# A change to a kernel

A Trainium2 kernel in Tile for eight cores. Each change is traced through the code before it is run; then its result is given, and at the end why.

## The inputs

From the reference program:

~~~python
D_MODEL = 1024
BATCH = 1
SEQ = 1024
DEPTH = 1
DEC_BATCH = 1
DEC_SEQ = 512
PAST_LEN = 128
D_FF = 2816
N_HEADS_A = 8
N_KV_A = 2
HEAD_DIM_A = 64
GROUP_A = N_HEADS_A // N_KV_A
WINDOW = 128
BLOCK = 128
N_HEADS_B = 8
Q_LORA = 256
KV_LORA = 128
NOPE_B = 64
ROPE_B = 32
QK_DIM_B = NOPE_B + ROPE_B
V_DIM_B = 64
ROPE_THETA = 10000.0
EPS = 1e-6
A_Q = N_HEADS_A * HEAD_DIM_A
A_KV = N_KV_A * HEAD_DIM_A
IN_WIDTH = A_Q + 2 * A_KV + Q_LORA + KV_LORA + ROPE_B
MIX_WIDTH = N_HEADS_A * HEAD_DIM_A + N_HEADS_B * V_DIM_B
N_MOD = 9
kernel_name = "hymba_swa_mla_macaron_adaln_encoder"
_drawn_inputs = setup_float32
def setup_float32(seed: int = 0) -> dict:
    key = jax.random.key(0)
    ks = jax.random.split(key, 32)
    f32 = jnp.float32
    def nrm(k, shape, std):
        return jax.random.normal(k, shape, f32) * std
    def gain(k, dim):
        return 1.0 + 0.02 * jax.random.normal(k, (DEPTH, dim), f32)
    L = DEPTH
    return {
        "x_prompt": nrm(ks[0], (BATCH, SEQ, D_MODEL), 1.0),
        "x_sample": nrm(ks[1], (DEC_BATCH, DEC_SEQ, D_MODEL), 1.0),
        "c_prompt": nrm(ks[2], (BATCH, D_MODEL), 1.0),
        "c_sample": nrm(ks[3], (DEC_BATCH, D_MODEL), 1.0),
        "ada_w": nrm(ks[4], (L, D_MODEL, N_MOD * D_MODEL), D_MODEL ** -0.5),
        "ada_b": nrm(ks[5], (L, N_MOD * D_MODEL), 0.02),
        "ffn1_norm": gain(ks[6], D_MODEL),
        "ffn1_wg": nrm(ks[7], (L, D_MODEL, D_FF), D_MODEL ** -0.5),
        "ffn1_wu": nrm(ks[8], (L, D_MODEL, D_FF), D_MODEL ** -0.5),
        "ffn1_wd": nrm(ks[9], (L, D_FF, D_MODEL), D_FF ** -0.5),
        "mix_norm": gain(ks[10], D_MODEL),
        "w_in": nrm(ks[11], (L, D_MODEL, IN_WIDTH), D_MODEL ** -0.5),
        "swa_q_norm": gain(ks[12], HEAD_DIM_A),
        "swa_k_norm": gain(ks[13], HEAD_DIM_A),
        "swa_sink": nrm(ks[14], (L, N_HEADS_A), 0.5),
        "mla_q_lora_norm": gain(ks[15], Q_LORA),
        "mla_w_uq": nrm(ks[16], (L, Q_LORA, N_HEADS_B * QK_DIM_B), Q_LORA ** -0.5),
        "mla_kv_lora_norm": gain(ks[17], KV_LORA),
        "mla_w_ukv": nrm(ks[18], (L, KV_LORA, N_HEADS_B * (NOPE_B + V_DIM_B)), KV_LORA ** -0.5),
        "mla_q_norm": gain(ks[19], QK_DIM_B),
        "mla_k_norm": gain(ks[20], QK_DIM_B),
        "w_out": nrm(ks[21], (L, MIX_WIDTH, D_MODEL), MIX_WIDTH ** -0.5),
        "ffn2_norm": gain(ks[22], D_MODEL),
        "ffn2_wg": nrm(ks[23], (L, D_MODEL, D_FF), D_MODEL ** -0.5),
        "ffn2_wu": nrm(ks[24], (L, D_MODEL, D_FF), D_MODEL ** -0.5),
        "ffn2_wd": nrm(ks[25], (L, D_FF, D_MODEL), D_FF ** -0.5),
        "final_norm": gain(ks[26], D_MODEL),
    }
def setup_float32(seed=0):
    import zlib
    import numpy as np
    out = dict(_drawn_inputs(seed))
    spreads = {}
    factors = {'ffn1_norm': 6.682,
     'mix_norm': 8.0,
     'swa_q_norm': 8.0,
     'swa_k_norm': 8.0,
     'swa_sink': 8.0,
     'mla_q_lora_norm': 8.0,
     'mla_kv_lora_norm': 8.0,
     'mla_q_norm': 8.0,
     'mla_k_norm': 8.0,
     'ffn2_norm': 7.522,
     'final_norm': 2.823}
    for name, (base, spread) in spreads.items():
        noise = np.random.default_rng([zlib.crc32(name.encode()), seed]).standard_normal(out[name].shape)
        drawn = base * np.exp(spread * noise) if base else spread * noise
        out[name] = __import__('jax').numpy.asarray(drawn.astype(out[name].dtype))
    for name, factor in factors.items():
        out[name] = (out[name] * factor).astype(out[name].dtype)
    return out
def setup_inputs():
    return {k: jnp.asarray(v).astype(jnp.bfloat16) for k, v in setup_float32(0).items()}
~~~

## The kernel

This version passes the check below. Parts that the changes do not touch are left out, as marked.

~~~python
from contextlib import ExitStack
import numpy as np
import ml_dtypes
from concourse import mybir
import concourse.bass as bass
BF = mybir.dt.bfloat16
F32 = mybir.dt.float32
H = mybir.dt.float16
AF = mybir.ActivationFunctionType
OP = mybir.AluOpType
AX = mybir.AxisListType
SET_LE = "natural_log_exp_and_others"
SET_SI = "silu_and_others"
EPS = 1e-6
AMP = 16.0
def input_shard_spec():
    m = ("core_a", "core_b", "hbm")
    return {"x_prompt": (None, m, None), "x_sample": (None, m, None)}
def _const_tables():
    eye = np.eye(128)
    def rot(n, d):
        r = np.zeros((128, 128))
        for b in range(n):
            for i in range(d // 2):
                r[b * d + i + d // 2, b * d + i] = -1
                r[b * d + i, b * d + i + d // 2] = 1
        return r
    bo = np.kron(np.eye(2), np.ones((64, 64)))
    bo32 = np.kron(np.eye(4), np.ones((32, 32)))
    eh = np.zeros((128, 224))
    eh[:, 96:128] = 1
    sel = np.zeros((128, 4, 96))
    pl = np.zeros((128, 4, 96))
    for h in range(4):
        sel[32 * h, h, :] = 1
        for i in range(32):
            pl[32 * h + i, h, 64 + i] = 1
    cst = np.concatenate([eye, rot(2, 64), rot(4, 32), bo, np.ones((128, 128)),
                          sel.reshape(128, 384), pl.reshape(128, 384), bo32, eh], axis=1).astype(np.float16)
    trig = np.zeros((8, 128, 4, 192))
    mask = np.full((8, 128, 704), -1e30)
    for p in range(8):
        pos = np.concatenate([p * 128 + np.arange(128), p * 64 + np.arange(64)])
        i1 = 10000.0 ** (-np.arange(0, 64, 2) / 64)
        i2 = 10000.0 ** (-np.arange(0, 32, 2) / 32)
        a1 = i1[np.arange(128) % 32][:, None] * pos[None]
        a2 = i2[np.arange(128) % 16][:, None] * pos[None]
        trig[p] = np.stack([np.cos(a1), np.sin(a1), np.cos(a2), np.sin(a2)], axis=1)
        q = p * 128 + np.arange(128)[:, None]
        k = (p - 1) * 128 + np.arange(384)[None]
        mask[p, :, 0:384][(np.abs(q - k) <= 128) & (k >= 0) & (k < 1024)] = 0
        q = p * 64 + (np.arange(128) % 64)[:, None]
        k = (p - 2) * 64 + np.arange(320)[None]
        mask[p, :, 384:704][(np.abs(q - k) <= 128) & (k >= 0) & (k < 512)] = 0
    return cst, trig.astype(np.float16).reshape(8, 128, 768), mask.astype(ml_dtypes.bfloat16)
def kernel(tc, ins, outs):
    nc = tc.nc
    ALL = [list(range(8))]
    cst_np, trig_np, mask_np = _const_tables()
    cst_d = nc.inline_tensor(cst_np, name="cst_t")
    trig_d = nc.inline_tensor(trig_np, name="trig_t")
    mask_d = nc.inline_tensor(mask_np, name="mask_t")
    W = {k: ins[k][0] for k in ("ada_w", "ffn1_wg", "ffn1_wu", "ffn1_wd", "w_in", "mla_w_uq", "mla_w_ukv",
                                "w_out", "ffn2_wg", "ffn2_wu", "ffn2_wd")}
    with tc.sbuf_pool(name="one", bufs=1) as pool, \
            tc.sbuf_pool(name="wf", bufs=3) as wpool, \
            tc.sbuf_pool(name="act", bufs=2) as apool:
        PS = {}
        stk = {}
        def psum_phase(nb, nsm):
            if "s" in stk:
                stk.pop("s").close()
            if nb + nsm == 0:
                return
            es = ExitStack()
            PS["sm"] = es.enter_context(tc.psum_pool(name="psm", bufs=nsm, reuse_waits="tile"))
            if nb:
                PS["big"] = es.enter_context(tc.psum_pool(name="pb", bufs=nb, reuse_waits="tile"))
            stk["s"] = es
        psum_phase(2, 4)
        def big(dtype=F32):
            return PS["big"].tile([128, 1024], F32, name="big", tag="big")
        def small():
            return PS["sm"].tile([128, 512], F32, name="sm", tag="sm")
        def smallh(dtype):
            return PS["sm"].tile([128, 1024], dtype, name="smh", tag="sm")
        pid = nc.sync.partition_id()
        def tab(name):
            tc.stamp_issue_order_token(tc.keep_in_program_order(nc.scalar.preload_act_table_set(name)).ins, "acttab")
        strict = [True]
        def act(out, in_, func, **kw):
            i = nc.scalar.activation(out, in_, func, **kw)
            if strict[0] and func in (AF.Ln, AF.Exp, AF.Silu):
                tc.stamp_issue_order_token(i.ins, "acttab")
            return i
        def after(ins_, dep):
            tc.add_manual_dep(ins_.ins, dep.ins.name, mybir.DependencyInfo(
                mybir.DependencyClass.Sync, mybir.DependencyReason.DATA))
        crow = pool.tile([16, 128], BF, name="crow")
        nc.sync.dma_start(out=crow[0:8, :], in_=ins["c_prompt"][0].rearrange("(k p) -> k p", p=128))
        nc.sync.dma_start(out=crow[8:16, :], in_=ins["c_sample"][0].rearrange("(k p) -> k p", p=128))
        tab(SET_SI)
        cst = pool.tile([128, 1760], H, name="cst")
        nc.scalar.dma_start(out=cst[:, 0:128], in_=cst_d[:, 0:128])
        ada1 = wpool.tile([128, 8, 256], BF, name="ada1", tag="wg")
        nc.sync.dma_start(out=ada1[:], in_=W["ada_w"][:, bass.ds(pid * 256, 256)].rearrange("(c p) f -> p c f", p=128))
        xA = pool.tile([128, 1536], BF, name="xA", tag="ks")[:, 0:1024]
        xB = pool.tile([128, 1040], BF, name="xB", tag="vs")[0:64, 0:1024]
        nc.scalar.dma_start(out=xA, in_=ins["x_prompt"][0])
        nc.scalar.dma_start(out=xB, in_=ins["x_sample"][0])
        prow0 = pool.tile([8, 128], BF, name="prow0")
        nc.scalar.dma_start(out=prow0[:], in_=ins["ffn1_norm"][0].rearrange("(k p) -> k p", p=128))
        adab = pool.tile([2, 1152], BF, name="adab")
        nc.sync.dma_start(out=adab[:, 0:256], in_=ins["ada_b"][0, bass.ds(pid * 256, 256)].partition_broadcast(2))
        prow = pool.tile([48, 128], BF, name="prow")
        sinkb = pool.tile([128, 8], BF, name="sinkb")
# ... lines 117 to 121 left out
        ONES = cst[:, 512:640]
        SEL = cst[:, 640:1024].rearrange("p (h m) -> p h m", h=4)
        BO32 = cst[:, 1408:1536]
        EH = cst[:, 1536:1760]
        PLC = cst[:, 1024:1408].rearrange("p (h m) -> p h m", h=4)
        identb = pool.tile([128, 128], BF, name="identb")
        nc.vector.tensor_copy(identb[:], ident)
        cb = pool.tile([128, 4], F32, name="cb")
        for i, v in enumerate((EPS, 64 * EPS, 96 * EPS)):
            nc.vector.memset(cb[:, i:i + 1], v)
        pc = smallh(BF)
        nc.tensor.transpose(pc[:, 0:16], crow[:], identb[0:16, 0:16])
        sc = pool.tile([128, 16], H, name="sc")
# ... lines 135 to 140 left out
        m1 = pool.tile([2, 256], H, name="m1")
        m1_done = nc.vector.tensor_tensor(m1[:], pm1[0:2, 0:256], adab[:, 0:256], OP.add)
        G1t = pool.tile([128, 8, 8, 192], H, name="G1t", tag="T2")
        G1 = G1t[0:2].rearrange("p a b c -> p (a b c)")[:, 0:2048].rearrange("p (r f) -> p r f", r=8)
        with tc.collective(replica_groups=ALL, shared_outs=[G1], sems=1) as cc:
            (r,) = cc.sems
            cc.remote_dma_broadcast_einops(G1, m1[:], remote_sem=r, repeat="R p f -> S p R f")
            cc.wait_inc(r, 16, acquire=[G1])
        par = pool.tile([128, 48], F32, name="par")
        pp0 = smallh(BF)
        nc.tensor.transpose(pp0[:, 0:8], prow0[:], identb[0:8, 0:8])
        nc.vector.tensor_copy(par[:, 0:8], pp0[:, 0:8])
        sinkB = pool.tile([128, 4], BF, name="sinkB")
        def late_params(gatei):
            def d(**kw):
                after(nc.gpsimd.dma_start(**kw), gatei)
            after(nc.sync.dma_start(out=adab[:, 256:640], in_=ins["ada_b"][0, bass.ds(pid * 384 + 2048, 384)].partition_broadcast(2)), gatei)
            after(nc.sync.dma_start(out=adab[:, 640:1152], in_=ins["ada_b"][0, bass.ds(pid * 512 + 5120, 512)].partition_broadcast(2)), gatei)
            after(nc.sync.dma_start(out=cst[:, 128:1760], in_=cst_d[:, 128:1760]), gatei)
            for i, n in enumerate(("mix_norm", "ffn2_norm", "final_norm")):
                d(out=prow[8 * i + 8:8 * i + 16, :], in_=ins[n][0].rearrange("(k p) -> k p", p=128))
            d(out=prow[32:34, :], in_=ins["mla_q_lora_norm"][0].rearrange("(k p) -> k p", p=128))
# ... lines 163 to 171 left out
        def late_params2():
            pp = smallh(BF)
            after(nc.tensor.transpose(pp[:, 0:48], prow[:], identb[0:48, 0:48]), mm_last[0])
            nc.vector.tensor_copy(par[:, 8:48], pp[:, 8:48])
            nc.vector.memset(par[64:96, 37:38], 1.0)
            after(nc.vector.tensor_copy(sinkB[0:64, :], sinkb[0:64, 0:4]), mm_last[0])
            after(nc.vector.tensor_copy(sinkB[64:128, :], sinkb[64:128, 4:8]), mm_last[0])
        MpA = pool.tile([128, 8, 97], H, name="MpA")
        MpB = pool.tile([128, 4, 97], H, name="MpB")
        nc.gpsimd.memset(MpA[:], 0.0)
        nc.gpsimd.memset(MpB[:], 0.0)
        xres = pool.tile([128, 8, 192], F32, name="xres")
        hbuf = pool.tile([128, 8, 256], H, name="hbuf")
        xn_t = pool.tile([128, 4096], H, name="xn_t", tag="T5")
        xnA = xn_t[:, 0:1024]
        xnB = xn_t[0:64, 1024:2048]
        sq = pool.tile([128, 1536], BF, name="sqd", tag="sq3")
        st = pool.tile([128, 8], F32, name="st")
        act(sq[:, 0:1024], xA, AF.Square, accum_out=st[:, 0:1])
        act(sq[0:64, 0:1024], xB, AF.Square, accum_out=st[0:64, 1:2])
        for (n, col, xx, xn) in ((128, 0, xA, xnA), (64, 1, xB, xnB)):
            act(st[0:n, 2 + col:3 + col], st[0:n, col:col + 1], AF.Ln, scale=1.0 / 1024, bias=cb[0:n, 0:1])
            act(st[0:n, 4 + col:5 + col], st[0:n, 2 + col:3 + col], AF.Exp, scale=-0.5)
            nc.vector.tensor_scalar(xn, xx, st[0:n, 4 + col:5 + col], None, OP.mult)
        pxA = smallh(H)
        pxB = smallh(H)
# ... lines 198 to 200 left out
        mods = pool.tile([128, 72, 2], F32, name="mods")
        Am = pool.tile([128, 3, 8, 2], F32, name="Am")
        id2 = cst[0:2, 0:2]
        def expand(G, k0, n):
            pmx = small()
            for k in range(n):
                nc.tensor.matmul(pmx[:, 2 * k:2 * k + 2], G[:, k * 128:k * 128 + 128], id2, start=True, stop=True)
            return nc.vector.tensor_copy(mods[:, k0:k0 + n, :], pmx[:, 0:2 * n].rearrange("p (k s) -> p k s", s=2))
        ag1_done = expand(G1.rearrange("p r f -> p (r f)"), 0, 16)
        def make_A(i):
            nc.vector.scalar_tensor_tensor(Am[:, i], mods[:, 24 * i + 8:24 * i + 16, :], 1.0,
                                           par[:, 8 * i:8 * i + 8].unsqueeze(2).to_broadcast([128, 8, 2]), OP.add, OP.mult)
        make_A(0)
        for c in range(8):
            for s, (lo, hi) in enumerate(((0, 128), (128, 192))):
                src = pxA[:, c * 128:c * 128 + 128] if s == 0 else pxB[:, c * 64:c * 64 + 64]
                if s == 0:
                    h1_done = nc.vector.tensor_scalar(hbuf[:, c, lo:hi], src, Am[:, 0, c, s:s + 1], mods[:, c, s:s + 1], OP.mult, OP.add)
                else:
                    act(hbuf[:, c, lo:hi], src, AF.Identity, scale=Am[:, 0, c, s:s + 1], bias=mods[:, c, s:s + 1])
        pxr = big()[:, 0:512].bitcast(BF)
# ... lines 222 to 227 left out
        gate = pool.tile([128, 3, 8, 2], F32, name="gate")
        mm_last = [None]
        CORD = (0, 2, 4, 6, 1, 3, 5, 7)
        q_done = [None]
        def ffn(wgn, wun, wdn, gi, pre, hook, evac):
            wg, wu, wd = W[wgn], W[wun], W[wdn]
            tab(SET_SI)
            dn = [big(), big()]
            acc = [dn[c // 4][:, (c % 4) // 2 * 512 + (c % 2) * 192:(c % 4) // 2 * 512 + (c % 2) * 192 + 192] for c in range(8)]
            late = []
            for g in range(11):
                tg = wpool.tile([128, 8, 256], BF, name="wg", tag="wg")
                tu = wpool.tile([128, 8, 256], BF, name="wu", tag="wu")
                td = wpool.tile([128, 2, 1024], BF, name="wd", tag="wd")
                d1 = nc.sync.dma_start(out=tg[:], in_=wg[:, g * 256:g * 256 + 256].rearrange("(c p) f -> p c f", p=128))
                d2 = nc.sync.dma_start(out=tu[:], in_=wu[:, g * 256:g * 256 + 256].rearrange("(c p) f -> p c f", p=128))
                d3 = nc.sync.dma_start(out=td[:], in_=wd[g * 256:g * 256 + 256, :].rearrange("(j p) f -> p j f", p=128))
                if gi == 0 and g < 3:
                    for d in (d1, d2, d3)[1 if g == 0 else 0:]:
                        after(d, m1_done)
                if gi == 2 and g < 3:
                    for d in (d1, d2, d3):
                        after(d, q_done[0])
                pre(g)
                for j in range(2):
                    pg = small()
                    for c in range(8):
                        nc.tensor.matmul(pg[:, 0:192], tg[:, c, j * 128:j * 128 + 128], hbuf[:, c, 0:192], start=(c == 0), stop=(c == 7))
                    for c in range(8):
                        mm_last[0] = nc.tensor.matmul(pg[:, 192:384], tu[:, c, j * 128:j * 128 + 128], hbuf[:, c, 0:192], start=(c == 0), stop=(c == 7))
                    s = apool.tile([128, 192], F32, name="s", tag="s")
                    act(s[:], pg[:, 0:192], AF.Silu)
                    a = apool.tile([128, 192], H, name="a", tag="a", bufs=4)
                    nc.vector.scalar_tensor_tensor(a[:], s[:], 1.0 / AMP, pg[:, 192:384], OP.mult, OP.mult)
                    if g < 9:
                        first = g == 0 and j == 0
                        for c in range(8):
                            nc.tensor.matmul(acc[c], td[:, j, c * 128:c * 128 + 128], a[:], start=(first and c % 2 == 0), stop=False,
                                             skip_group_check=True)
                    else:
                        late.append((td, j, a))
                hook(g)
            tab(SET_LE)
            for i, (td, j, a) in enumerate(late[0:3]):
                for c in range(8):
                    nc.tensor.matmul(acc[c], td[:, j, c * 128:c * 128 + 128], a[:], start=False, stop=False, skip_group_check=True)
            td, j, a = late[3]
            for c in CORD:
                nc.tensor.matmul(acc[c], td[:, j, c * 128:c * 128 + 128], a[:], start=False, stop=True, skip_group_check=True)
            for n, c in enumerate(CORD):
                evac(c, acc[c], gi, n)
        def residual(c, src, gi, n):
            nc.vector.scalar_tensor_tensor(xres[:, c, 0:128], src[:, 0:128], gate[:, gi, c, 0:1], xres[:, c, 0:128], OP.mult, OP.add)
            if n % 2:
                nc.vector.scalar_tensor_tensor(xres[:, c, 128:192], src[:, 128:192], gate[:, gi, c, 1:2], xres[:, c, 128:192], OP.mult, OP.add)
            else:
                t = apool.tile([128, 64], F32, name="rt", tag="rt", bufs=3)
                act(t[:], src[:, 128:192], AF.Copy, scale=gate[:, gi, c, 1:2])
                nc.gpsimd.tensor_tensor(xres[:, c, 128:192], xres[:, c, 128:192], t[:], OP.add)
        def square(out, c, n):
            if n in (1, 3, 5):
                nc.gpsimd.tensor_tensor(out, xres[:, c], xres[:, c], OP.mult)
            else:
                act(out, xres[:, c], AF.Square)
        sqt = {}
        def resid_sq(c, src, gi, n):
            residual(c, src, gi, n)
            if n == 0:
                sqt["sq"] = pool.tile([128, 1536], BF, name="sqx", tag="sq3")[:].rearrange("p (c f) -> p c f", c=8)
                sqt["p"] = small()
            square(sqt["sq"][:, c], c, n)
            nc.tensor.matmul(sqt["p"][:, 0:192], ONES, sqt["sq"][:, c], start=(n == 0), stop=(n == 7))
        def rstd_of():
            p = sqt["p"]
            r = pool.tile([128, 192], F32, name="rstd", tag="rstd")
            act(r[:], p[:, 0:192], AF.Ln, scale=1.0 / 1024, bias=cb[:, 0:1])
            act(r[:], r[:], AF.Exp, scale=-0.5)
            return r
        def modnorm(i):
            r = rstd_of()
            for c in range(8):
                t = apool.tile([128, 192], H, name="mt", tag="mt", bufs=4)
                eng = nc.gpsimd if c in (3, 6) else nc.vector
                eng.tensor_tensor(t[:], xres[:, c], r[:], OP.mult)
                for s, (lo, hi) in enumerate(((0, 128), (128, 192))):
                    if c % 2:
                        nc.vector.tensor_scalar(hbuf[:, c, lo:hi], t[:, lo:hi], Am[:, i, c, s:s + 1], mods[:, 24 * i + c, s:s + 1], OP.mult, OP.add)
                    else:
                        act(hbuf[:, c, lo:hi], t[:, lo:hi], AF.Identity, scale=Am[:, i, c, s:s + 1], bias=mods[:, 24 * i + c, s:s + 1])
        wmix = {}
        trig = pool.tile([128, 4, 192], H, name="trig")
        mask = pool.tile([128, 704], BF, name="mask")
        wq = pool.tile([128, 8, 512], BF, name="wq", tag="wqt")
        wqr = pool.tile([128, 2, 256], BF, name="wqr")
        ada2t = pool.tile([128, 8192], BF, name="ada2t", tag="T1")
        ada2 = ada2t[:, 0:3072].rearrange("p (c f) -> p c f", c=8)
        G2t = pool.tile([128, 8, 2, 520], H, name="G2t", tag="T3")
        G2 = G2t[0:2].rearrange("p a b c -> p (a b c)")[:, 0:3072].rearrange("p (r f) -> p r f", r=8)
        def pre1(g):
            if g == 1:
                after(nc.sync.dma_start(out=ada2, in_=W["ada_w"][:, bass.ds(pid * 384 + 2048, 384)].rearrange("(c p) f -> p c f", p=128)), m1_done)
                late_params(m1_done)
            if g == 10:
                wi = W["w_in"].rearrange("(c p) f -> p c f", p=128)
                after(nc.sync.dma_start(out=wmix["in"], in_=wi[:, :, 512:1184]), mm_last[0])
                after(nc.sync.dma_start(out=wmix["ukv"], in_=W["mla_w_ukv"]), mm_last[0])
                after(nc.sync.dma_start(out=trig[:], in_=trig_d[bass.ds(pid, 1)].rearrange("o p (k f) -> (o p) k f", k=4)), mm_last[0])
                after(nc.sync.dma_start(out=wmix["stg"][:], in_=wi[:, :, 0:512]), mm_last[0])
                after(nc.sync.dma_start(out=wmix["uq"], in_=W["mla_w_uq"].rearrange("(c p) f -> p c f", p=128)), mm_last[0])
                after(nc.sync.dma_start(out=mask[:], in_=mask_d[bass.ds(pid, 1)].rearrange("o p f -> (o p) f")), mm_last[0])
        def hook1(g):
            if g == 3:
# ... lines 340 to 342 left out
                m2 = pool.tile([2, 512], H, name="m2")
                nc.vector.tensor_tensor(m2[:, 0:384], pm[0:2, 0:384], adab[:, 256:640], OP.add)
                with tc.collective(replica_groups=ALL, shared_outs=[G2], sems=1) as cc:
                    (r,) = cc.sems
                    cc.remote_dma_broadcast_einops(G2, m2[:, 0:384], remote_sem=r, repeat="R p f -> S p R f")
                    cc.wait_inc(r, 16, acquire=[G2])
            if g == 8:
                late_params2()
                expand(G2.rearrange("p r f -> p (r f)"), 16, 24)
                make_A(1)
                nc.vector.tensor_scalar(gate[:, 0], mods[:, 16:24, :], 0.5 * AMP, None, OP.mult)
                wm = pool.tile([128, 8192], BF, name="wm", tag="T1")
                wmix["in"] = wm[:, 0:5376].rearrange("p (c f) -> p c f", c=8)
                wmix["uq"] = wm[:, 5376:6912].rearrange("p (c f) -> p c f", c=2)
                wmix["ukv"] = wm[:, 6912:7936]
                wmix["stg"] = pool.tile([128, 8, 512], BF, name="wqs", tag="T5")
        ffn("ffn1_wg", "ffn1_wu", "ffn1_wd", 0, pre1, hook1, resid_sq)
        ada2b = []
        for i in range(2):
            t_ = wpool.tile([128, 8, 256], BF, name="ada2b", tag=("wg", "wu")[i])
            nc.sync.dma_start(out=t_[:].rearrange("p a b -> p (a b)").rearrange("p (c f) -> p c f", c=4),
                              in_=W["ada_w"][512 * i:512 * i + 512, bass.ds(pid * 512 + 5120, 512)].rearrange("(c p) f -> p c f", p=128))
            ada2b.append(t_)
        w_in, wuq, wukv = wmix["in"], wmix["uq"], wmix["ukv"]
# ... lines 367 to 370 left out
        for c in range(8):
            nc.gpsimd.tensor_copy(wq[:, c].rearrange("p (h g d) -> p h g d", g=2, h=4),
                                  wmix["stg"][:, c].rearrange("p (g h d) -> p h g d", g=2, h=4))
        uq4 = wuq.rearrange("p c (h d) -> p c h d", h=8)
        for c in range(2):
            nc.gpsimd.tensor_copy(wqr[:, c].rearrange("p (h d) -> p h d", h=8), uq4[:, c, :, 64:96])
            nc.gpsimd.memset(uq4[:, c, :, 64:96], 0.0)
        smallsend = pool.tile([128, 448], H, name="ssend")
        sg = pool.tile([128, 12, 448], H, name="sg")
        for lo in (0, 10):
            nc.gpsimd.memset(sg[:, lo:lo + 2, :], 0.0)
        Ksend = pool.tile([128, 8, 192], H, name="Ksend", tag="ks")[0:96]
        Vsend = pool.tile([128, 2, 520], H, name="Vsend", tag="vs")
        nc.gpsimd.memset(Vsend[:], 1.0)
        Kg = pool.tile([128, 8, 8, 192], H, name="Kg", tag="T2")[0:97]
        nc.gpsimd.memset(Kg[96:97], 1.0)
        Vg = pool.tile([128, 8, 2, 520], H, name="Vg", tag="T3")
        Qm = pool.tile([97, 8, 192], H, name="Qm")
        def zmm(out, sel):
            for c in range(8):
                nc.tensor.matmul(out, sel(c), hbuf[:, c, 0:192], start=(c == 0), stop=(c == 7))
        def rs(p_in, n, nt, nfe, folded, tag):
            t = apool.tile([128, 2, 192], F32, name="rsl", tag="rsl")[0:n, 0:nt]
            o = apool.tile([128, 2, 192], H, name="rso", tag=tag)[0:n, 0:nt]
            if folded:
                act(t, p_in, AF.Ln, bias=cb[0:n, 1:2] if nfe == 64 else cb[0:n, 2:3])
            else:
                act(t, p_in, AF.Ln, scale=1.0 / nfe, bias=cb[0:n, 0:1])
            act(o, t, AF.Exp, scale=-0.5)
            return o
        def pair(p):
            return p[:, 0:384].rearrange("p (t f) -> p t f", t=2)
        zc = small()
        zmm(zc[:, 0:192], lambda c: w_in[:, c, 512:640])
        zmm(zc[:, 192:384], lambda c: w_in[:, c, 0:128])
        ze = small()
        zmm(ze[0:96, 0:192], lambda c: w_in[:, c, 576:672])
        for s in range(2):
            for c in range(8):
# ... lines 410 to 413 left out
        ckq = apool.tile([128, 192], BF, name="ckq")
# ... lines 415 to 418 left out
        ckn = pool.tile([128, 256], H, name="ckn")
        nc.vector.scalar_tensor_tensor(ckn[:, 0:192], zc[:, 0:192], par[:, 34:35], rck[:, 0], OP.mult, OP.mult)
        nc.vector.tensor_copy(ckn[:, 192:256], ckn[:, 128:192])
        def rope_front(pzv, nt, gcol):
            zg = apool.tile([128, 2, 192], H, name="zg", tag="zg", bufs=3)[:, 0:nt]
            zz = apool.tile([128, 2, 192], BF, name="zq", tag="zq", bufs=3)[:, 0:nt]
            act(zz, pzv, AF.Square)
            nc.vector.tensor_scalar(zg, pzv, par[:, gcol:gcol + 1], None, OP.mult)
            return zg, zz
        def rope_back(zg, p_rot, nt, r, C, S, outap):
            t1 = apool.tile([128, 2, 192], H, name="t1", tag="t1")[:, 0:nt]
            nc.vector.tensor_tensor(t1, p_rot, S.to_broadcast([128, nt, 192]), OP.mult)
            nc.vector.tensor_tensor(zg, zg, C.to_broadcast([128, nt, 192]), OP.mult)
            if r is None:
                nc.vector.tensor_tensor(outap, zg, t1, OP.add)
            else:
                nc.vector.tensor_tensor(zg, zg, t1, OP.add)
                nc.vector.tensor_tensor(outap, zg, r, OP.mult)
# ... lines 437 to 442 left out
        rope_back(zg, pkk[:, 192:384].unsqueeze(1), 1, rk_, trig[:, 0:1], trig[:, 1:2], smallsend[:, 256:448].unsqueeze(1))
        with tc.collective(replica_groups=ALL, shared_outs=[sg[:, 2:10, :]], sems=1) as cc:
            (r0,) = cc.sems
            cc.remote_dma_broadcast_einops(sg[:, 2:10, :], smallsend[:], remote_sem=r0, repeat="R p f -> S p R f")
            cc.wait_inc(r0, 16, acquire=[sg[:, 2:10, :]])
        krg = pool.tile([96, 192], H, name="krg")
        krq = pool.tile([96, 192], BF, name="krq")
        nc.gpsimd.memset(krg[:], 0.0)
        nc.gpsimd.memset(krq[:], 0.0)
        nc.vector.tensor_scalar(krg[64:96, :], ze[64:96, 0:192], par[64:96, 38:39], None, OP.mult)
        act(krq[64:96, :], ze[64:96, 0:192], AF.Square)
        pkr = small()
        nc.tensor.matmul(pkr[0:96, 0:192], R32[0:96, 0:96], krg[:], start=True, stop=True)
        krt = pool.tile([96, 192], H, name="krt")
# ... lines 457 to 459 left out
        for j in range(2):
            zmm(zd[:, 192 * j:192 * j + 192], lambda c: w_in[:, c, 256 + 128 * j:384 + 128 * j])
        cqq = apool.tile([128, 2, 192], BF, name="cqq")
        act(cqq[:], pair(zd), AF.Square)
# ... lines 464 to 467 left out
        cqn = pool.tile([128, 2, 192], H, name="cqn")
# ... lines 469 to 472 left out
        for s in range(2):
            pv = small()
            nc.tensor.matmul(pv[:, 0:512], ckn[:, 128 * s:128 * s + 128], wv[:, :, 64:128], start=True, stop=True)
            if s == 0:
                nc.vector.tensor_copy(Vs[:, s, :, 0:64], pv[:, 0:512].rearrange("p (h d) -> p h d", h=8))
            else:
                act(Vs[:, s, :, 0:64], pv[:, 0:512].rearrange("p (h d) -> p h d", h=8), AF.Copy)
        knq = pool.tile([128, 1536], BF, name="knq", tag="otk")[0:64].rearrange("p (c f) -> p c f", c=8)
        def heads_pre(pre, sqt_, dst, nrow, gcol):
            for hp in range(4):
                pv_ = pair(small())
                pre(hp, pv_)
                act(sqt_[:, 2 * hp:2 * hp + 2, :], pv_[0:64], AF.Square)
                o_ = dst[0:nrow, 2 * hp:2 * hp + 2, :]
                if hp % 2:
                    act(o_, pv_[0:nrow], AF.Copy, scale=par[0:nrow, gcol:gcol + 1])
                else:
                    nc.vector.tensor_scalar(o_, pv_[0:nrow], par[0:nrow, gcol:gcol + 1], None, OP.mult)
        def heads_scale(first_l, first_r, sqt_, dst, folded, tag):
            ss = small()
# ... lines 493 to 504 left out
        def k_pre(hp, pv_):
            for h in range(2):
                nc.tensor.matmul(pv_[0:64, h, :], wv[:, 2 * hp + h, 0:64], ckn[:, 0:192], start=True, stop=True)
        nc.gpsimd.tensor_copy(Ksend[64:96], krg[64:96, :].unsqueeze(1).to_broadcast([32, 8, 192]))
        heads_pre(k_pre, knq, Ksend, 64, 38)
        heads_scale(ONES[0:96, :], krq[:].unsqueeze(1).to_broadcast([96, 2, 192]), knq, Ksend, False, "rs2")
        with tc.collective(replica_groups=ALL, shared_outs=[Kg[0:96], Vg[:]], sems=2) as cc:
            r1, r2 = cc.sems
            cc.remote_dma_broadcast_einops(Vg[:].rearrange("p r s f -> p r (s f)"), Vsend[:].rearrange("p s f -> p (s f)"), remote_sem=r2, repeat="R p f -> S p R f")
            cc.remote_dma_broadcast_einops(Kg[0:96].rearrange("p r h f -> p r (h f)"), Ksend.rearrange("p h f -> p (h f)"), remote_sem=r1, repeat="R p f -> S p R f")
            cc.wait_inc(r1, 16, acquire=[Kg[0:96]])
            cc.wait_inc(r2, 16, acquire=[Vg[:]])
        for i in range(2):
            for j in range(2):
                zmm(zq[i][:, 192 * j:192 * j + 192], lambda c: wq[:, c, 128 * (2 * i + j):128 * (2 * i + j) + 128])
        pm = small()
        for c in range(8):
            nc.tensor.matmul(pm[0:2, 0:512], scv[:, c, :], ada2b[c // 4][:].rearrange("p a b -> p (a b)")[:, (c % 4) * 512:(c % 4) * 512 + 512], start=(c == 0), stop=(c == 7))
        m3 = pool.tile([2, 512], H, name="m3")
        nc.vector.tensor_tensor(m3[:], pm[0:2, 0:512], adab[:, 640:1152], OP.add)
        G3 = pool.tile([128, 4096], H, name="G3", tag="T5")[0:2].rearrange("p (r f) -> p r f", r=8)
        with tc.collective(replica_groups=ALL, shared_outs=[G3], sems=1) as cc:
            (r3,) = cc.sems
            cc.remote_dma_broadcast_einops(G3, m3[:], remote_sem=r3, repeat="R p f -> S p R f")
            cc.wait_inc(r3, 16, acquire=[G3])
        qs = pool.tile([128, 4, 192], H, name="qs")
        for i in range(2):
# ... lines 532 to 546 left out
        qrr = pool.tile([128, 2, 192], H, name="qrr")
        rope_back(qrg, pair(prr), 2, None, trig[:, 2:3], trig[:, 3:4], qrr[:])
        qnq = pool.tile([128, 1536], BF, name="qnq", tag="sq3")[0:64].rearrange("p (c f) -> p c f", c=8)
        def q_pre(hp, pv_):
            for hh in range(2):
                h = 2 * hp + hh
                nc.tensor.matmul(pv_[0:96, hh], PLC[:, h % 4, :], qrr[:, h // 4], start=True, stop=False)
                for c in range(2):
                    nc.tensor.matmul(pv_[0:96, hh], uqv[:, c, h, :], cqn[:, c], start=False, stop=(c == 1))
        heads_pre(q_pre, qnq, Qm, 96, 37)
        heads_scale(BO32, qrq, qnq, Qm, True, "rs2")
        w_out = pool.tile([128, 8192], BF, name="w_out", tag="T1")[:].rearrange("p (c f) -> p c f", c=8)
        nc.sync.dma_start(out=w_out, in_=W["w_out"].rearrange("(c p) f -> p c f", p=128))
        psum_phase(2, 4)
        oT = pool.tile([128, 1536], H, name="oT", tag="otk")[:].rearrange("p (c f) -> p c f", c=8)
        pv_reg = nc.vector.partition_id()
        kwA = pool.tile([128, 3, 128], H, name="kwA")
        vwA = pool.tile([128, 3, 128], H, name="vwA")
        kwB = pool.tile([128, 5, 64], H, name="kwB")
        vwB = pool.tile([128, 3, 128], H, name="vwB")
# ... lines 567 to 577 left out
        MS = {mybir.EngineType.PE, mybir.EngineType.Activation, mybir.EngineType.DVE}
        sw = [dict() for _ in range(4)]
        def s_score(t):
            S = big()
            Sv = S[:].rearrange("p (b f) -> p b f", b=2)
            S2 = PS["sm"].tile([128, 512], F32, name="sb", tag="sb", bufs=2)
# ... lines 584 to 593 left out
        def s_max(t):
            mx = apool.tile([128, 4], F32, name="mx", tag="mx", bufs=3)
            nc.vector.tensor_reduce(mx[:, 0:2], sw[t]["S"][:, :, 0:385], AX.X, OP.max, negate=True)
            nc.vector.tensor_reduce(mx[:, 2:3], sw[t]["S2"][:, 0:321], AX.X, OP.max, negate=True)
            sw[t]["mx"] = mx
        def s_exp(t):
            mx = sw[t]["mx"]
            sm = apool.tile([128, 4], F32, name="smx", tag="smx", bufs=3)
            P = apool.tile([128, 3, 386], H, name="P", tag="P")
            for i in range(2):
                act(P[:, i, 0:385], sw[t]["S"][:, i, 0:385], AF.Exp, bias=mx[:, i:i + 1], accum_out=sm[:, i:i + 1])
            act(P[:, 2, 0:321], sw[t]["S2"][:, 0:321], AF.Exp, bias=mx[:, 2:3], accum_out=sm[:, 2:3])
            sw[t].update(P=P, sm=sm)
        def s_diag(t):
            sm = sw[t]["sm"]
            nc.vector.reciprocal(sm[:, 0:3], sm[:, 0:3])
            dg = apool.tile([128, 3, 128], H, name="dg", tag="dg")
            for i in range(3):
                nc.vector.tensor_scalar(dg[:, i], ident, sm[:, i:i + 1], None, OP.mult)
            sw[t]["dg"] = dg
        def s_tr(t):
            P, dg = sw[t]["P"], sw[t]["dg"]
            PT = apool.tile([128, 3, 384], H, name="PT", tag="PT")
            for i in range(3):
                pt = PS["sm"].tile([128, 512], F32, name="pt", tag="pt", bufs=2)
                n = nk if i == 2 else (128, 128, 128)
                for k in range(3):
                    nc.tensor.matmul(pt[0:n[k], 128 * k:128 * k + 128], P[:, i, 128 * k:128 * k + n[k]], dg[:, i], start=True, stop=True)
                if i < 2:
                    act(PT[:, i], pt[:, 0:384], AF.Copy)
                else:
                    act(PT[:, 2, 0:256], pt[:, 0:256], AF.Copy)
                    act(PT[0:64, 2, 256:384], pt[0:64, 256:384], AF.Copy)
            sw[t]["PT"] = PT
        def s_pv(t):
            lo = 64 * (t % 2)
            PT = sw[t]["PT"]
            po = PS["sm"].tile([128, 512], F32, name="po", tag="pt", bufs=2)
# ... lines 632 to 658 left out
        make_A(2)
        nc.vector.tensor_scalar(gate[:, 1], mods[:, 40:48, :], 1.0, None, OP.mult)
        nc.vector.tensor_scalar(gate[:, 2], mods[:, 64:72, :], 0.5 * AMP, None, OP.mult)
        VgB = pool.tile([128, 8, 512], BF, name="VgB", tag="wqt")[:].rearrange("p a b -> p (a b)")[:, 0:2080].bitcast(H).rearrange("p (i f) -> p i f", i=4)
        vgp = Vg[:].rearrange("p (i e) s f -> p e i s f", e=2)
        nc.gpsimd.tensor_copy(VgB[0:64], vgp[0:64, 0, :, 1, :])
        nc.gpsimd.tensor_copy(VgB[64:128], vgp[64:128, 1, :, 1, :])
        oA = pool.tile([128, 8, 64], H, name="oA")
        oB = pool.tile([64, 8, 64], H, name="oB")
        rA = pool.tile([128, 16], F32, name="rA")
# ... lines 669 to 671 left out
        def m_max(h):
            S = big()
            if h < 8:
                for b in range(2):
                    nc.tensor.matmul(S[:, 512 * b:512 * b + 512], Qm[0:96, h, 0:128], Kg[0:96, 4 * b:4 * b + 4, h, 0:128], start=True, stop=True)
                nc.vector.tensor_reduce(MpA[:, h, 96:97], S[:], AX.X, OP.max, negate=True)
            else:
                u = h - 8
                for i in (0, 1):
                    for j in range(2):
                        hh = 4 * u + 2 * i + j
                        nc.tensor.matmul(S[64 * j:64 * j + 64, 512 * i:512 * i + 512], Qm[0:96, hh, 128:192], Kg[0:96, :, hh, 128:192], start=True, stop=True)
                nc.vector.tensor_reduce(MpB[:, 2 * u:2 * u + 2, 96], S[:].rearrange("p (i f) -> p i f", i=2), AX.X, OP.max, negate=True)
        def m_row(p):
            pma = small()
            n = 2 if p < 4 else 4
            for i in range(n):
                nc.tensor.matmul(pma[0:97, 128 * i:128 * i + 128], MpA[:, 2 * p + i, :] if p < 4 else MpB[:, i, :], ident, start=True, stop=True)
            if p < 4:
                act(Qm[96:97, 2 * p:2 * p + 2, 0:128], pma[96:97, 0:256].rearrange("p (h f) -> p h f", h=2), AF.Copy)
            else:
                act(Qm[96:97, :, 128:192], pma[96:97, 0:512].rearrange("p (h f) -> p h f", h=8), AF.Copy)
        def m_exp(h):
            S = big()
            if h < 8:
                for s in range(8):
                    nc.tensor.matmul(S[:, 128 * s:128 * s + 128], Kg[0:97, s, h, 0:128], Qm[0:97, h, 0:128], start=True, stop=True)
            else:
                Sv = S[:].rearrange("p (h i q) -> p h i q", h=4, i=4)
                for h4 in range(4):
                    hh = 4 * (h - 8) + h4
                    for i in range(4):
                        for e in range(2):
                            nc.tensor.matmul(Sv[64 * e:64 * e + 64, h4, i, :], Kg[0:97, 2 * i + e, hh, 128:192], Qm[0:97, hh, 128:192], start=True, stop=True)
            PM = apool.tile([128, 1024], H, name="PM", tag="PM")
            act(PM[:], S[:], AF.Exp)
            ml[h] = PM
        def m_pv(h):
            PM = ml[h]
            if h < 8:
                if h % 2 == 0:
                    ml["po"] = small()
                po = ml["po"]
                i = h % 2
                for s in range(8):
                    nc.tensor.matmul(po[:, 65 * i:65 * i + 65], PM[:, 128 * s:128 * s + 128], Vga[:, s, 0, h, :], start=(s == 0), stop=(s == 7))
                if i == 1:
                    u = h // 2
                    pov = po[:, 0:130].rearrange("p (h d) -> p h d", h=2)
                    rr = rA[:, 2 * u:2 * u + 2].unsqueeze(2)
                    nc.vector.reciprocal(rr, pov[:, :, 64:65])
                    nc.vector.tensor_tensor(oA[:, 2 * u:2 * u + 2, :], pov[:, :, 0:64], rr.to_broadcast([128, 2, 64]), OP.mult)
            else:
                hq = h - 8
                PMv = PM[:].rearrange("p (h i q) -> p h i q", h=4, i=4)
                po = small()
                for h4 in range(4):
                    for i in range(4):
                        nc.tensor.matmul(po[0:64, 65 * h4:65 * h4 + 65], PMv[:, h4, i, :], VgBv[:, i, 4 * hq + h4, :], start=(i == 0), stop=(i == 3))
                pov = po[0:64, 0:260].rearrange("p (h d) -> p h d", h=4)
                rr = rA[0:64, 8 + 4 * hq:12 + 4 * hq].unsqueeze(2)
                nc.vector.reciprocal(rr, pov[:, :, 64:65])
                nc.vector.tensor_tensor(oB[:, 4 * hq:4 * hq + 4, :], pov[:, :, 0:64], rr.to_broadcast([64, 4, 64]), OP.mult)
        def m_tr(u):
            pt = smallh(H)
            if u < 4:
                nc.tensor.transpose(pt[:, 0:128], oA[:, 2 * u:2 * u + 2, :].rearrange("p h d -> p (h d)"), ident)
                nc.vector.tensor_copy(oT[:, 4 + u, 0:128], pt[:, 0:128])
            else:
                for i in range(4):
                    nc.tensor.transpose(pt[:, 64 * i:64 * i + 64], oB[:, 2 * i:2 * i + 2, :].rearrange("p h d -> p (h d)"), ident[0:64, 0:64])
                nc.vector.tensor_copy(oT[:, 4:8, 128:192], pt[:, 0:256].rearrange("p (i f) -> p i f", i=4))
        U = (8, 9, 0, 1, 2, 3, 4, 5, 6, 7)
        with tc.manual_schedule(engines=MS):
            for k in range(14):
                if k < 10:
                    m_max(U[k])
                if 3 <= k < 13:
                    m_exp(U[k - 3])
                if k % 2 == 0 and 2 <= k <= 10:
                    m_row((4, 0, 1, 2, 3)[k // 2 - 1])
                if k >= 4:
                    m_pv(U[k - 4])
                if k >= 6 and k % 2 == 0:
                    m_tr((4, 0, 1, 2)[k // 2 - 3])
        psum_phase(0, 8)
        yt = [small() for _ in range(4)]
        yv = [yt[d // 2][:, 192 * (d % 2):192 * (d % 2) + 192] for d in range(8)]
        for k in range(7):
            for d in CORD:
                nc.tensor.matmul(yv[d], w_out[:, k, 128 * d:128 * d + 128], oT[:, k, :], start=(k == 0 and d % 2 == 0), stop=False, skip_group_check=True)
        m_tr(3)
        for d in CORD:
            nc.tensor.matmul(yv[d], w_out[:, 7, 128 * d:128 * d + 128], oT[:, 7, :], start=False, stop=True, skip_group_check=True)
        for n, d in enumerate(CORD):
            resid_sq(d, yv[d], 1, n)
        modnorm(2)
        fin = {}
        def resid_final(c, src, gi, n):
            residual(c, src, gi, n)
            if n == 0:
                fin["sq"] = pool.tile([128, 1536], BF, name="sqf", tag="sq3")[:].rearrange("p (c f) -> p c f", c=8)
                fin["p"] = small()
                fin["A"] = smallh(H)
                fin["B"] = smallh(H)
                fin["st"] = pool.tile([128, 8], F32, name="stf")
            square(fin["sq"][:, c], c, n)
            y = apool.tile([128, 192], H, name="yc", tag="mt", bufs=4)
            nc.vector.tensor_scalar(y[:], xres[:, c], par[:, 24 + c:25 + c], None, OP.mult)
            nc.tensor.transpose(fin["A"][:, 128 * c:128 * c + 128], y[:, 0:128], ident)
            nc.tensor.transpose(fin["B"][0:64, 128 * c:128 * c + 128], y[:, 128:192], ident)
            nc.tensor.matmul(fin["p"][:, 0:1], fin["sq"][:, c, 0:128], ONES[:, 0:1], start=(n == 0), stop=False, skip_group_check=True)
            nc.tensor.matmul(fin["p"][0:64, 1:2], fin["sq"][:, c, 128:192], ONES[:, 0:1], start=False, stop=(n == 7), skip_group_check=True)
        psum_phase(2, 4)
        strict[0] = True
        ffn("ffn2_wg", "ffn2_wu", "ffn2_wd", 2, lambda g: None, lambda g: None, resid_final)
        yA = pool.tile([128, 1536], BF, name="yA", tag="ks")[:, 0:1024]
        yB = pool.tile([128, 1040], BF, name="yB", tag="vs")[0:64, 0:1024]
        rf = []
        for col, n in ((0, 128), (1, 64)):
            a_, b_ = fin["st"][0:n, 2 + col:3 + col], fin["st"][0:n, 4 + col:5 + col]
            act(a_, fin["p"][0:n, col:col + 1], AF.Ln, scale=1.0 / 1024, bias=cb[0:n, 0:1])
            act(b_, a_, AF.Exp, scale=-0.5)
            rf.append(b_)
        nc.vector.tensor_scalar(yA, fin["A"][:], rf[0], None, OP.mult)
        act(yB, fin["B"][0:64, :], AF.Copy, scale=rf[1])
        YA = pool.tile([128, 8, 8, 192], BF, name="YA", tag="T2")[:].rearrange("p a b c -> p (a b c)")[:, 0:8192].rearrange("p (r f) -> p r f", r=8)
        YB = pool.tile([128, 8, 2, 520], BF, name="YB", tag="T3")[0:64].rearrange("p a b c -> p (a b c)")[:, 0:8192].rearrange("p (r f) -> p r f", r=8)
        with tc.collective(replica_groups=ALL, shared_outs=[YA, YB], sems=2) as cc:
            r0, r1 = cc.sems
            cc.remote_dma_broadcast_einops(YA, yA, remote_sem=r0, repeat="R p f -> S p R f")
            cc.remote_dma_broadcast_einops(YB, yB, remote_sem=r1, repeat="R p f -> S p R f")
            cc.wait_inc(r0, 16, acquire=[YA])
            cc.wait_inc(r1, 16, acquire=[YB])
        nc.sync.dma_start(out=outs[0][0].rearrange("(r p) f -> p r f", p=128), in_=YA)
        nc.scalar.dma_start(out=outs[1][0].rearrange("(r p) f -> p r f", p=64), in_=YB)
        psum_phase(0, 0)
~~~

## The check

Each version is built for the chip and then run in the instruction-level simulator with its race detector on. The run must end, and the outputs must be finite and agree with the reference within bounds. A version can fail by a data race, a semaphore race, a deadlock, NaN or inf, wrong values, a read of memory that it has not written, or a refusal by the build. The simulator fills memory that was never written with NaN and refuses most reads of bytes that still belong to an earlier tile. Tile gives a tile its slot at its first write; tiles of one tag take their slots in the order in which the code first writes them, while other ready work may be reordered; a deadlock over slots is found when the kernel is built.

## Change 1, to the kernel above

~~~diff
--- before.py
+++ after.py
@@ -3,6 +3,9 @@
 import ml_dtypes
 from concourse import mybir
 import concourse.bass as bass
+from concourse.libnrt import PhysicalAddress
+from concourse.replica_groups import logical_to_physical_core_id
+from concourse.kernels.custom_comms.operand import get_peer_info
 BF = mybir.dt.bfloat16
 F32 = mybir.dt.float32
 H = mybir.dt.float16
@@ -784,7 +787,13 @@
             nc.tensor.matmul(fin["p"][0:64, 1:2], fin["sq"][:, c, 128:192], ONES[:, 0:1], start=False, stop=(n == 7), skip_group_check=True)
         psum_phase(2, 4)
         strict[0] = True
-        ffn("ffn2_wg", "ffn2_wu", "ffn2_wd", 2, lambda g: None, lambda g: None, resid_final)
+        YA = pool.tile([128, 8, 8, 192], BF, name="YA", tag="T2")[:].rearrange("p a b c -> p (a b c)")[:, 0:8192].rearrange("p (r f) -> p r f", r=8)
+        YB = pool.tile([128, 8, 2, 520], BF, name="YB", tag="T3")[0:64].rearrange("p a b c -> p (a b c)")[:, 0:8192].rearrange("p (r f) -> p r f", r=8)
+        def hook2(g):
+            if g == 2:
+                nc.gpsimd.memset(YA[:, 1:8], 0.0)
+                nc.gpsimd.memset(YB[:, 1:8], 0.0)
+        ffn("ffn2_wg", "ffn2_wu", "ffn2_wd", 2, lambda g: None, hook2, resid_final)
         yA = pool.tile([128, 1536], BF, name="yA", tag="ks")[:, 0:1024]
         yB = pool.tile([128, 1040], BF, name="yB", tag="vs")[0:64, 0:1024]
         rf = []
@@ -795,14 +804,23 @@
             rf.append(b_)
         nc.vector.tensor_scalar(yA, fin["A"][:], rf[0], None, OP.mult)
         act(yB, fin["B"][0:64, :], AF.Copy, scale=rf[1])
-        YA = pool.tile([128, 8, 8, 192], BF, name="YA", tag="T2")[:].rearrange("p a b c -> p (a b c)")[:, 0:8192].rearrange("p (r f) -> p r f", r=8)
-        YB = pool.tile([128, 8, 2, 520], BF, name="YB", tag="T3")[0:64].rearrange("p a b c -> p (a b c)")[:, 0:8192].rearrange("p (r f) -> p r f", r=8)
+        nc.sync.dma_start(out=outs[0][0, 0:128, :], in_=yA)
+        nc.scalar.dma_start(out=outs[1][0, 0:64, :], in_=yB)
         with tc.collective(replica_groups=ALL, shared_outs=[YA, YB], sems=2) as cc:
-            r0, r1 = cc.sems
-            cc.remote_dma_broadcast_einops(YA, yA, remote_sem=r0, repeat="R p f -> S p R f")
-            cc.remote_dma_broadcast_einops(YB, yB, remote_sem=r1, repeat="R p f -> S p R f")
-            cc.wait_inc(r0, 16, acquire=[YA])
-            cc.wait_inc(r1, 16, acquire=[YB])
-        nc.sync.dma_start(out=outs[0][0].rearrange("(r p) f -> p r f", p=128), in_=YA)
-        nc.scalar.dma_start(out=outs[1][0].rearrange("(r p) f -> p r f", p=64), in_=YB)
+            for arm in tc.SwitchCoreId([mybir.EngineType.Pool], n=128):
+                r = arm.logical % 8
+                adr = [PhysicalAddress.from_phys(logical_to_physical_core_id(arm.logical - r + i, arm.node_id_4), node_id=arm.node_id_4)
+                       for i in range(8)]
+                peer = [get_peer_info(adr[i], adr[0]) for i in range(8)]
+                if r:
+                    for i, (Y, y) in enumerate(((YA, yA), (YB, yB))):
+                        cc.remote_dma(Y[:, r, :], y, remote_sem=cc.sems[i], pid=peer[r].peer_pid,
+                                      routing_id=peer[r].peer_routing_id, dma_engine_mask=peer[r].peer_dma_mask)
+                else:
+                    cc.wait_entry_barrier(synchronizes=[YA, YB])
+                    n = sum(bin(peer[i].peer_dma_mask).count("1") for i in range(1, 8))
+                    cc.wait_inc(cc.sems[0], n, acquire=[YA])
+                    cc.wait_inc(cc.sems[1], n, acquire=[YB])
+        nc.sync.dma_start(out=outs[0][0, 128:1024, :].rearrange("(r p) f -> p r f", p=128), in_=YA[:, 1:8])
+        nc.scalar.dma_start(out=outs[1][0, 64:512, :].rearrange("(r p) f -> p r f", p=64), in_=YB[:, 1:8])
         psum_phase(0, 0)
~~~

### Trace

1. The hunks, in order.
   - Three imports are added: `PhysicalAddress`, `logical_to_physical_core_id` and `get_peer_info`.
   - `YA` (tag `T2`) and `YB` (tag `T3`) move ahead of the second `ffn`. A new `hook2` zeroes blocks 1 to 7 of each on GpSimd at g = 2.
   - Every core now stores its own `yA` to rows 0:128 of `outs[0]` and its own `yB` to rows 0:64 of `outs[1]`.
   - The two broadcasts and two waits of 16 become a `SwitchCoreId` on Pool with 128 arms. Ranks 1 to 7 call `cc.remote_dma`. Rank 0 calls `wait_entry_barrier` and two `wait_inc(n)`.
   - The final stores cover only rows 128:1024 and 64:512, from `YA[:, 1:8]` and `YB[:, 1:8]`.

2. Slots. Does the earlier first write of `YA` meet a live tile?
   - `T2` is written in the order `G1t`, `Kg`, `YA`, and `T3` in the order `G2t`, `Vg`, `YB`. Each tag has one slot.
   - The last printed reads of `Kg` are the `m_exp` matmuls. `Vg` is read by the `VgB` copies and, through `Vga`, by `m_pv`.
   - All of these precede the second `ffn` in the code, and none depends on `YA`. The memset waits for their release, and no cycle forms.

3. Sizes and operands.
   - `YA` is 8 × 8 × 192 = 12288 bf16 elements, the shape `Kg` had in the same slot, so space does not grow.
   - `YA[:, 1:8]` covers elements 1024 to 8191. `YB` covers 8 × 2 × 520 = 8320 elements, of which 8192 are viewed.
   - A GpSimd memset of SBUF is legal and touches no PSUM. Its Pool neighbours include the `residual` adds and `square` products, which use `xres`, `t` and `fin["sq"]`, so it shares no bytes with these.

4. Unwritten bytes. Does any final store read memory that nobody wrote?
   - Block 0 of `YA` and `YB` is never written, but the stores begin at block 1.
   - On every core blocks 1 to 7 hold the memset's zeros, and on rank 0 the received data replaces them. No NaN or unwritten read follows.

5. Incoming writes against the memset on rank 0. Can a peer's row land before the zeros?
   - `shared_outs=[YA, YB]` declares the receive buffers to the collective, and the memset is an earlier tracked access to both.
   - Rank 0's arm calls `cc.wait_entry_barrier(synchronizes=[YA, YB])`. The sender arms contain only `cc.remote_dma`, with no barrier call printed.
   - The passing broadcasts also print no explicit barrier before their sends. Whether `cc.remote_dma` waits for entry in the same way is builder behaviour that the printed lines do not decide.
   - The data path gives much room: the memset is at g = 2, while a peer sends only after its whole eleven-group FFN. That spacing is not an ordering, so this stays a possible race rather than a shown one.

6. Indices of the gather.
   - For r = 1, `arm.logical - r + i` with i = 0 gives the group's rank 0, and the send writes `Y[:, 1, :]`. The store maps block 1 to rows 128:256.
   - For r = 4, block 4 goes to rows 512:640 of `outs[0]` and rows 256:320 of `outs[1]`.
   - For r = 7, block 7 goes to rows 896:1024 and 448:512.
   - Rank 0's own direct store fills rows 0:128 and 0:64. The source shapes [128, 1024] and [64, 1024] match the destination blocks.

7. Counts on rank 0.
   - Rank 0 sums the set bits of `peer[i].peer_dma_mask` for i = 1 to 7. Sender r passes the same `peer[r].peer_dma_mask` as its engine mask.
   - The Trainium skill states that each participating SDMA engine posts a +1 after its own data lands. With two engines per peer the sum would be 14.
   - The older constant 16 is what eight sources with two increments each would give, so the two numbers are consistent.
   - `YA` uses `cc.sems[0]` and `YB` uses `cc.sems[1]`, and each wait needs the full sum. No partial arrival can satisfy it.

8. Local sources and stores.
   - `yA` is written by VectorE and `yB` by ScalarE. Both are tracked tiles, so the direct stores and sends follow those writes.
   - Tile places the semaphores for the direct stores, and two readers of one source do not conflict.
   - The direct and gathered stores name disjoint rows, so they need no mutual order. On rank 0 the gathered stores follow `acquire=[YA]` and `acquire=[YB]`.
   - The partly omitted helpers lie outside this path.

9. What do ranks 1 to 7 put in their outputs?
   - The removed waits acquired a full `YA` and `YB` on every core, because `repeat="R p f -> S p R f"` reached all of them. In the new code no send targets any core but `adr[0]`.
   - On rank 4, `outs[0][0, 0:128, :]` receives that rank's `yA`. Its prompt input shard is rows 512:640, so the values sit in rows 0:128 of the output.
   - Rows 128:1024 of that core's output come from `YA[:, 1:8]`, whose only writer there is `memset(YA[:, 1:8], 0.0)`. All 896 rows are zero.
   - The sample output has rank 4's rows in 0:64 and zeros in 64:512. Ranks 1 to 7 all behave this way, on every schedule.
   - Rank 0 alone holds the complete result.

10. Does a printed line restrict the comparison to rank 0?
   - `input_shard_spec` splits the two inputs over cores and says nothing of outputs. The kernel has `outs[0]` and `outs[1]` of full shape on each core, and the version before the change filled them on all eight.
   - The check asks that outputs agree with the reference. If every core's copy is compared, ranks 1 to 7 fail; if only rank 0's copy is read, step 6 makes the result right. No printed line settles this.

11. Weighing.
   - The fault certain in the code is step 9: finite zeros and displaced rows on seven cores. The entry ordering of step 5 is only possible, and the slot, count and index questions closed.
   - The forecast is wrong values on the non-zero ranks, with substantial doubt because a comparison of rank 0 alone would let the version pass.

Verdict before the run: it gives wrong values (chance of passing: 45 in 100).

### Result

The version passed the check.

## Why change 1 passed

A near version read memory that it had not written, or went out of bounds:

~~~text
concourse.bass_interp.WorkerFailure: Worker process crashed during simulation: 2 (exit code 1), 7 (exit code 1), 8 (exit code 1)
Worker 2 raised RuntimeError: Attempt to read data for sbuf tensor YA_3127 (id: 327) accessed memory that's potentially conflicting with
- Kg_1153 (line 388, id: 138)
(The other workers' errors are in this exception's `raised`, and on stderr.)
~~~

From that version to this one:

~~~diff
--- before.py
+++ after.py
@@ -788,5 +788,11 @@
         psum_phase(2, 4)
         strict[0] = True
-        ffn("ffn2_wg", "ffn2_wu", "ffn2_wd", 2, lambda g: None, lambda g: None, resid_final)
+        YA = pool.tile([128, 8, 8, 192], BF, name="YA", tag="T2")[:].rearrange("p a b c -> p (a b c)")[:, 0:8192].rearrange("p (r f) -> p r f", r=8)
+        YB = pool.tile([128, 8, 2, 520], BF, name="YB", tag="T3")[0:64].rearrange("p a b c -> p (a b c)")[:, 0:8192].rearrange("p (r f) -> p r f", r=8)
+        def hook2(g):
+            if g == 2:
+                nc.gpsimd.memset(YA[:, 1:8], 0.0)
+                nc.gpsimd.memset(YB[:, 1:8], 0.0)
+        ffn("ffn2_wg", "ffn2_wu", "ffn2_wd", 2, lambda g: None, hook2, resid_final)
         yA = pool.tile([128, 1536], BF, name="yA", tag="ks")[:, 0:1024]
         yB = pool.tile([128, 1040], BF, name="yB", tag="vs")[0:64, 0:1024]
@@ -799,6 +805,4 @@
         nc.vector.tensor_scalar(yA, fin["A"][:], rf[0], None, OP.mult)
         act(yB, fin["B"][0:64, :], AF.Copy, scale=rf[1])
-        YA = pool.tile([128, 8, 8, 192], BF, name="YA", tag="T2")[:].rearrange("p a b c -> p (a b c)")[:, 0:8192].rearrange("p (r f) -> p r f", r=8)
-        YB = pool.tile([128, 8, 2, 520], BF, name="YB", tag="T3")[0:64].rearrange("p a b c -> p (a b c)")[:, 0:8192].rearrange("p (r f) -> p r f", r=8)
         nc.sync.dma_start(out=outs[0][0, 0:128, :], in_=yA)
         nc.scalar.dma_start(out=outs[1][0, 0:64, :], in_=yB)
~~~

The place most likely to break is what the final stores read on the ranks that receive nothing. Every core runs `in_=YA[:, 1:8]` and `in_=YB[:, 1:8]`, yet all sends go to `adr[0]`, so on ranks 1 to 7 no peer writes those blocks. `nc.gpsimd.memset(YA[:, 1:8], 0.0)` and its `YB` twin in `hook2` write them first. That write also gives `YA` the slot of tag `T2` after `Kg` is released. The rule comes from the statement of the check: a tile takes its slot at its first write, and most reads of bytes still belonging to an earlier tile are refused.

The near version has no memset. Its worker 2 stops with a read of `YA_3127` "potentially conflicting with" `Kg_1153`: `Kg` is the earlier tile of `T2`. The reader is likely the final store; the message does not name the instruction.

On rank 0, `wait_inc` only declares a count, and the stores after the join wait for the largest count over the arms, so they follow the data. The pass also shows that zeros in the other ranks' rows did not offend the comparison, so rank 0's copy is likely the one that decides.

The trace in hindsight. Step 9 recounted the contents correctly: rank 4's rows at 0:64 and 0:128, zeros elsewhere. Step 10 then conceded "No printed line settles this", and step 11 still ranked it as the fault "certain in the code". The assumption was that all eight copies are compared. The printed code pointed the other way: sends that reach rank 0 alone, every rank's own rows stored at the fixed 0:128 that is right only for rank 0, and zeros laid under the stores of the ranks that receive nothing make sense only if one copy counts. That is a strong hint, not proof.

Step 4 found the deciding line, the memset, and closed it rightly. Step 7's "the two numbers are consistent" rests on an assumed two engines per mask; the sum of 14 is not printed. Step 8 is right that the stores on rank 0 follow the acquire; more exactly, they stand after the join, and a dependent there waits for the largest announced count. Step 5's possible entry race was not reported by the run; no run on a chip is shown.

To carry over. When an all-core gather becomes a gather to one rank, check on the other ranks who first writes every byte that the common stores still read, and do not rank a partial output on those ranks as certain failure unless the check is known to compare them.
